# Phase 3: new split of the second modulation product between GpSimd and VectorE, with flat 384-column VectorE pieces, plus a tidy-up of names and debug switches

A Trainium2 kernel in raw Bass, reviewed for correctness before it was run.

## The reference

~~~python
import jax, jax.numpy as jnp
from jax import lax
import numpy as np
D_MODEL = 1024
BATCH = 1
SEQ = 1024
DEPTH = 1
HEAD_DIM = 64
N_HEADS = D_MODEL // HEAD_DIM
N_SB_HEADS = N_HEADS // 2
N_DSA_HEADS = N_HEADS - N_SB_HEADS
SB_WIDTH = N_SB_HEADS * HEAD_DIM
DSA_WIDTH = N_DSA_HEADS * HEAD_DIM
MIX_WIDTH = SB_WIDTH + DSA_WIDTH
KV_LORA = D_MODEL // 4
N_IDX_HEADS = 4
IDX_DIM = 64
TOPK_MAX = 256
Q_BLOCK = 128
D_FF = -(-8 * D_MODEL // (3 * 256)) * 256
RMS_EPS = 1e-6
IN_SIZES = (SB_WIDTH, SB_WIDTH, SB_WIDTH,
            DSA_WIDTH, KV_LORA,
            N_IDX_HEADS * IDX_DIM, IDX_DIM,
            N_IDX_HEADS)
IN_COLS = sum(IN_SIZES)
kernel_name = "hybrid_stickbreak_dsa_adaln_block"
def _rmsnorm(x, gain):
    xf = x.astype(jnp.float32)
    y = xf * lax.rsqrt(jnp.mean(xf * xf, axis=-1, keepdims=True) + RMS_EPS)
    return (y * gain.astype(jnp.float32)).astype(x.dtype)
def _modulate(h, shift, scale):
    return h * (1.0 + scale[:, None, :]) + shift[:, None, :]
def _alibi_slopes(n):
    return 2.0 ** (-8.0 * jnp.arange(1, n + 1, dtype=jnp.float32) / n)
def _stick_breaking_attention(q, k, v):
    B, S, H, dh = q.shape
    scale = dh ** -0.5
    outs = []
    for i in range(S // Q_BLOCK):
        q0, end = i * Q_BLOCK, (i + 1) * Q_BLOCK
        z = jnp.einsum('bthd,bshd->bhts', q[:, q0:end], k[:, :end]).astype(jnp.float32) * scale
        t_pos = q0 + jnp.arange(Q_BLOCK)[:, None]
        s_pos = jnp.arange(end)[None, :]
        causal = s_pos < t_pos
        log_1m_beta = jnp.where(causal, jax.nn.log_sigmoid(-z), 0.0)
        tail = lax.cumsum(log_1m_beta, axis=3, reverse=True) - log_1m_beta
        A = jnp.where(causal, jnp.exp(jax.nn.log_sigmoid(z) + tail), 0.0)
        outs.append(jnp.einsum('bhts,bshd->bthd', A.astype(v.dtype), v[:, :end]))
    return jnp.concatenate(outs, axis=1)
def _dsa_attention(q, k, v, q_idx, k_idx, w_idx, slopes, topk):
    B, S, H, dh = q.shape
    scale = dh ** -0.5
    idx_q_scale = IDX_DIM ** -0.5
    idx_w_scale = N_IDX_HEADS ** -0.5
    b_idx = jnp.arange(B)[:, None, None]
    s_pos = jnp.arange(S)
    def block(i):
        q0 = i * Q_BLOCK
        qb = lax.dynamic_slice_in_dim(q, q0, Q_BLOCK, axis=1)
        qib = lax.dynamic_slice_in_dim(q_idx, q0, Q_BLOCK, axis=1)
        wib = lax.dynamic_slice_in_dim(w_idx, q0, Q_BLOCK, axis=1)
        t_pos = q0 + jnp.arange(Q_BLOCK)
        causal = s_pos[None, :] <= t_pos[:, None]
        idx_logits = jnp.einsum('bthd,bsd->btsh', qib, k_idx).astype(jnp.float32) * idx_q_scale
        score = jnp.einsum('btsh,bth->bts', jax.nn.relu(idx_logits),
                           wib.astype(jnp.float32) * idx_w_scale)
        score = jnp.where(causal[None], score, -jnp.inf)
        _, sel = lax.top_k(score, topk)
        k_sel = k[b_idx, sel]
        v_sel = v[b_idx, sel]
        valid = sel <= t_pos[None, :, None]
        dist = (t_pos[None, :, None] - sel).astype(jnp.float32)
        logits = jnp.einsum('bthd,btkd->bhtk', qb, k_sel).astype(jnp.float32) * scale
        logits = logits - slopes[None, :, None, None] * dist[:, None]
        logits = jnp.where(valid[:, None], logits, -jnp.inf)
        p = jax.nn.softmax(logits, axis=-1)
        return jnp.einsum('bhtk,btkd->bthd', p.astype(v.dtype), v_sel)
    out = lax.map(block, jnp.arange(S // Q_BLOCK))
    return jnp.moveaxis(out, 0, 1).reshape(B, S, H, dh)
def _hybrid_mixer(h, w_in, kv_gain, w_uk, w_uv, sb_out_gain, dsa_out_gain, w_o, slopes, topk):
    B, S, _ = h.shape
    proj = h @ w_in
    sb_q, sb_k, sb_v, dsa_q, kv_lat, idx_q, idx_k, idx_w = jnp.split(
        proj, np.cumsum(IN_SIZES)[:-1], axis=-1)
    sb_heads = lambda t: t.reshape(B, S, N_SB_HEADS, HEAD_DIM)
    o_sb = _stick_breaking_attention(sb_heads(sb_q), sb_heads(sb_k), sb_heads(sb_v))
    kv = _rmsnorm(kv_lat, kv_gain)
    k_d = kv @ w_uk
    v_d = kv @ w_uv
    o_dsa = _dsa_attention(dsa_q.reshape(B, S, N_DSA_HEADS, HEAD_DIM), k_d, v_d,
                           idx_q.reshape(B, S, N_IDX_HEADS, IDX_DIM), idx_k, idx_w,
                           slopes, topk)
    o = jnp.concatenate([_rmsnorm(o_sb.reshape(B, S, SB_WIDTH), sb_out_gain),
                         _rmsnorm(o_dsa.reshape(B, S, DSA_WIDTH), dsa_out_gain)], axis=-1)
    return o @ w_o
def _swiglu(h, w_gate, w_up, w_down):
    return (jax.nn.silu(h @ w_gate) * (h @ w_up)) @ w_down
def setup_inputs(seed: int = 0) -> dict:
    key = jax.random.key(seed)
    ks = jax.random.split(key, 20)
    nrm = lambda k, shape, s: jax.random.normal(k, shape, jnp.float32) * s
    gain = lambda k, shape: 1.0 + nrm(k, shape, 0.02)
    L, D = DEPTH, D_MODEL
    return {
        "x": nrm(ks[0], (BATCH, SEQ, D), 1.0),
        "c": nrm(ks[1], (BATCH, D), 1.0),
        "w_mod": nrm(ks[2], (L, D, 6 * D), 0.5 * D ** -0.5),
        "b_mod": nrm(ks[3], (L, 6 * D), 0.02),
        "norm1_gain": gain(ks[4], (L, D)),
        "norm2_gain": gain(ks[5], (L, D)),
        "w_in": nrm(ks[6], (L, D, IN_COLS), D ** -0.5),
        "kv_gain": gain(ks[7], (L, KV_LORA)),
        "w_uk": nrm(ks[8], (L, KV_LORA, HEAD_DIM), KV_LORA ** -0.5),
        "w_uv": nrm(ks[9], (L, KV_LORA, HEAD_DIM), KV_LORA ** -0.5),
        "sb_out_gain": gain(ks[10], (L, SB_WIDTH)),
        "dsa_out_gain": gain(ks[11], (L, DSA_WIDTH)),
        "w_o": nrm(ks[12], (L, MIX_WIDTH, D), MIX_WIDTH ** -0.5),
        "w_gate": nrm(ks[13], (L, D, D_FF), D ** -0.5),
        "w_up": nrm(ks[14], (L, D, D_FF), D ** -0.5),
        "w_down": nrm(ks[15], (L, D_FF, D), D_FF ** -0.5),
        "w_mod_final": nrm(ks[16], (D, 2 * D), 0.5 * D ** -0.5),
        "b_mod_final": nrm(ks[17], (2 * D,), 0.02),
        "final_gain": gain(ks[18], (D,)),
    }
def reference(x, c, w_mod, b_mod, norm1_gain, norm2_gain, w_in, kv_gain, w_uk, w_uv,
              sb_out_gain, dsa_out_gain, w_o, w_gate, w_up, w_down,
              w_mod_final, b_mod_final, final_gain):
    S = x.shape[1]
    topk = min(TOPK_MAX, S // 4)
    slopes = _alibi_slopes(N_DSA_HEADS)
    c_act = jax.nn.silu(c)
    for l in range(DEPTH):
        mod = c_act @ w_mod[l] + b_mod[l]
        sh1, sc1, g1, sh2, sc2, g2 = jnp.split(mod, 6, axis=-1)
        h = _modulate(_rmsnorm(x, norm1_gain[l]), sh1, sc1)
        x = x + g1[:, None, :] * _hybrid_mixer(h, w_in[l], kv_gain[l], w_uk[l], w_uv[l],
                                               sb_out_gain[l], dsa_out_gain[l], w_o[l],
                                               slopes, topk)
        h = _modulate(_rmsnorm(x, norm2_gain[l]), sh2, sc2)
        x = x + g2[:, None, :] * _swiglu(h, w_gate[l], w_up[l], w_down[l])
    sh_f, sc_f = jnp.split(c_act @ w_mod_final + b_mod_final, 2, axis=-1)
    return _modulate(_rmsnorm(x, final_gain), sh_f, sc_f)
_drawn_inputs = setup_inputs
def setup_inputs(seed=0):
    import zlib
    import numpy as np
    out = dict(_drawn_inputs(seed))
    spreads = {}
    factors = {'norm2_gain': 8.0,
     'kv_gain': 8.0,
     'sb_out_gain': 23.408,
     'dsa_out_gain': 24.233,
     'final_gain': 8.796,
     'b_mod_final': 2.94}
    for name, (base, spread) in spreads.items():
        noise = np.random.default_rng([zlib.crc32(name.encode()), seed]).standard_normal(out[name].shape)
        drawn = base * np.exp(spread * noise) if base else spread * noise
        out[name] = __import__('jax').numpy.asarray(drawn.astype(out[name].dtype))
    for name, factor in factors.items():
        out[name] = (out[name] * factor).astype(out[name].dtype)
    return out
~~~

## The kernel before

This version passed the check below.

Parts that the change does not touch are left out, as marked.

~~~python
from contextlib import ExitStack
import concourse.bass as bass
from concourse import mybir
F32 = mybir.dt.float32
F32R = mybir.dt.float32r
I32 = mybir.dt.int32
ALU = mybir.AluOpType
ACT = mybir.ActivationFunctionType
AX = mybir.AxisListType
P = 128
SEQ = 1024
D = 1024
NT = SEQ // P
KD = D // P
HD = 64
NH = 8
NPAIR = NH // 2
KV = D // 4
NIH = 4
TOPK = 256
FF = 2816
NM = FF // P
EPS = 1e-6
BIG = 1e30
HALF = SEQ // 2
ZCLAMP = 40.0
C_SBQ, C_SBK, C_SBV, C_DQ, C_LAT = 0, 512, 1024, 1536, 2048
C_IQ = C_LAT + KV
C_IK = C_IQ + NIH * HD
IKW = HD + NIH
NACT = 3
R_BMOD, R_N1, R_N2, R_KV, R_SBG, R_DG, R_C = 0, 48, 56, 64, 66, 70, 74
NROWS = R_C + KD
def soff(i):
    return P * (i * (i + 1) // 2)
class Kit:
    def __init__(self, nc):
        self.nc, self.used = nc, []
    def sem(self, name):
        self.used.append(self.nc.alloc_semaphore(name=name))
        return self.used[-1]
    def release(self):
        self.nc.clear_and_free_semaphores(self.used)
        self.nc.all_engine_barrier()
        self.used = []
    def sems(self, name, n):
        return [self.sem(f"{name}{i}") for i in range(n)]
def sbuf(nc, ctx, name, shape, dt=F32):
    return ctx.enter_context(nc.sbuf_tensor(name, shape, dt))
def psum(nc, ctx, name, shape, dt=F32):
    return ctx.enter_context(nc.psum_tensor(name, shape, dt))
def phase0(nc, k, g, A):
    with ExitStack() as ctx:
        xt = sbuf(nc, ctx, "xt", [P, NT, D])
        wm = sbuf(nc, ctx, "wm", [P, 2, KD, 512])
        acc = sbuf(nc, ctx, "mod_acc", [P, 4, 512])
        vec = sbuf(nc, ctx, "vec", [P, P])
        junk = sbuf(nc, ctx, "sq_junk", [P, 2, D])
# ... lines 59 to 74 left out
        csil_ready = k.sem("csil_ready")
        chain = k.sem("mod_chain")
        accd = k.sem("mod_acc_done")
        modm = k.sem("mod_summed")
        mbs = k.sem("mod_biased")
# ... lines 80 to 93 left out
        with nc.Block() as block:
            @block.sync
            def _(sp):
                for src, r, n in rows:
                    sp.dma_start(vec[r:r + n, :], src.rearrange("a (r p) -> (a r) p", p=P)).then_inc(vec_loaded, 16)
                for j in range(4):
                    if j >= 2:
                        for i in range(4 * j - 8, 4 * j - 4):
                            sp.dma_start(xt[:, i, :], xb[i]).then_inc(x_loaded[i], 16)
                        sp.wait_ge(accd, j - 1)
                    sp.dma_start(wm[:, j % 2], w_mod[:, :, 512 * j:512 * j + 512]).then_inc(wm_loaded[j % 2], 16)
            @block.gpsimd
            def _(pool):
# ... lines 107 to 128 left out
            def _(act):
                act.wait_ge(cols_ready, 1)
                act.activation(g.csil[:], g.cols[:, R_C:R_C + KD], ACT.Silu).then_inc(csil_ready, 1)
                def square(i):
                    act.wait_ge(x_loaded[i], 16)
# ... lines 134 to 158 left out
            def _(pe):
                pe.wait_ge(const_ready, 2)
                pe.wait_ge(vec_loaded, 16 * len(rows))
                pe.transpose(ps_v[:, 0:NROWS], vec[0:NROWS, :], g.ident[0:NROWS, 0:NROWS]).then_inc(vecT, 1)
                def transposes(n):
# ... lines 164 to 173 left out
                for j in range(4):
                    pe.wait_ge(accd, j + 1)
                    for t in range(4):
                        m = pe.matmul(ps_m[:, 4 * j + t:4 * j + t + 1], acc[:, j, P * t:P * t + P],
                                      g.ones[:, 0:1], start=(j == 0 and t == 0), stop=True,
                                      skip_group_check=True)
# ... lines 180 to 183 left out
            def _(dve):
                for h in range(NH):
                    dve.memset(g.qscale[HD * (h % 2):HD * (h % 2) + HD, 12 + h // 2:13 + h // 2],
                                0.125 * 2.0 ** (h + 1)).then_inc(scales_set, 1)
# ... lines 188 to 193 left out
                for j in range(4):
                    dve.wait_ge(wm_loaded[j % 2], 16 * (j // 2 + 1))
                    dve.tensor_scalar(acc[:, j], wm[:, j % 2, 0], g.csil[:, 0:1], None, ALU.mult).then_inc(chain, 1)
                    for t in range(1, KD):
                        dve.wait_ge(chain, 7 * j + t)
                        dve.scalar_tensor_tensor(out=acc[:, j], in0=wm[:, j % 2, t], scalar=g.csil[:, t:t + 1],
                                                 in1=acc[:, j], op0=ALU.mult, op1=ALU.add)\
                           .then_inc(chain if t < KD - 1 else accd, 1)
                dve.wait_ge(modm, 4)
                dve.tensor_tensor(mb[:], ps_m[:, 0:16], g.cols[:, 0:16], ALU.add).then_inc(mbs, 1)
# ... lines 204 to 223 left out
def phase1(nc, k, g, A, scr):
    with ExitStack() as ctx:
# ... lines 226 to 303 left out
        with nc.Block() as block:
            @block.sync
            def _(sp):
                def load(i, n):
                    if n >= 2:
                        sp.wait_ge(wlo, i + (n - 1))
                    c = fixed[n] if n < N1 else P * (n - N1)
                    src = w_in[:, :, bass.ds(i * P + c, P)] if n >= N1 else w_in[:, :, c:c + width(n)]
                    sp.dma_start(raw[:, n % 2, :, 0:width(n)], src).then_inc(raw_loaded[n % 2], 16)
                def stack_q(n):
# ... lines 314 to 323 left out
                def store(i, n):
                    for x, (part, ready) in enumerate(((evh, hi), (evl, lo))):
                        sp.wait_ge(ready, i + (n + 1))
                        sp.dma_start(scr[bass.ds(i + (n - N1), 1), x].rearrange("a p n -> (a p) n"),
                                     part[:, n % 2].bitcast(F32)).then_inc(spill[n % 2], 16)
                load(0, 0)
# ... lines 330 to 352 left out
            def _(act):
# ... lines 354 to 394 left out
                def step(i, j):
                    evac(i, N1 + j, g.qscale[:, bass.ds(i + j, 1)])
                    e_hi(i, N1 + j, spills=base_spill[(N1 + j) % 2])
                def count(first):
# ... lines 399 to 404 left out
                BT = (3, 2)
                CT = 31 // sum(BT) * 2
# ... lines 407 to 409 left out
                for t in range(2):
                    act.wait_ge(scd, len(units) - 1 + t)
                    act.activation(rl[:, t], evf[:, (T_LAT + t) % 2], ACT.Square).then_inc(sqr, 1)
                for b in range(BT[0]):
# ... lines 414 to 508 left out
            def _(pe):
# ... lines 510 to 538 left out
                pe.wait_ge(sqr, 2)
                pe.wait_ge(rel, len(units))
                for i in range(NT):
                    for t in range(2):
# ... lines 543 to 562 left out
            def _(dve):
# ... lines 564 to 581 left out
                NB = NT - 2
# ... lines 583 to 609 left out
                done = [0]
                def then(ins):
                    ins.then_inc(sl, 1)
                    done[0] += 1
                    dve.wait_ge(sl, done[0])
# ... lines 615 to 651 left out
def phase2(nc, k, g, scr):
    GRP = [[(G, b) for b in range(4 * G + 3, -1, -1)] for G in range(2)]
    HU = sum(len(x) for x in GRP)
    NU = 2 * HU
# ... lines 656 to 664 left out
    R = 4
    ZS = 5
    with ExitStack() as ctx:
# ... lines 668 to 710 left out
        with nc.Block() as block:
            @block.sync
            def _(sp):
                scr2 = scr.rearrange("t x p n -> (t x p) n")
                def load(i, ahead, j):
                    for dst, t0, parts in ((qh, 0, (0, 0)), (ql, 0, (1, 1)), (ks, 4, (0, 1)), (vt, 8, (0, 1))):
                        for x in range(2):
                            d = dst[HD * x:HD * x + HD, j]
                            r = (2 * t0 + ahead + parts[x]) * P + HD * j
                            src = scr2[r:r + HD, :] if i is None else scr2[bass.ds(i * P + r, HD), :]
                            sp.dma_start(d if dst is vt else d.bitcast(F32), src).then_inc(loaded[j], 16)
                load(None, 0, 0)
                load(None, 0, 1)
                with sp.Fori(0, NH - 2, 2) as i:
                    for j in range(2):
                        sp.wait_ge(vd, i * HU + (HU * (j + 1) + R))
                        load(i, 2, j)
            @block.scalar
            def _(act):
                act.sem_inc(ar, ZS)
                act.preload_act_table_set("natural_log_exp_and_others")
                with act.Fori(0, NH // 2) as it:
                    def step(s):
                        if s in (0, HU):
# ... lines 735 to 761 left out
            def _(pool):
                pool.sem_inc(plr, R)
                pool.sem_inc(alr, R)
                with pool.Fori(0, NH // 2) as it:
                    for s in range(NU + 4):
                        u = s - 1
# ... lines 768 to 778 left out
            def _(dve):
                dve.sem_inc(mx, R)
                dve.sem_inc(od, 2)
                with dve.Fori(0, NH // 2) as it:
                    for s in range(-1, NU + 8):
                        u = s - 4
# ... lines 785 to 803 left out
                        if at(u) and group_end(u):
                            q = sum(group_end(x) for x in range(u))
                            j, G, b = units[u]
                            dve.wait_ge(tm, it * 4 + (q + 1))
                            dve.tensor_tensor(g.osb[HD * j:HD * j + HD, bass.ds(it, 1), HALF * G:HALF * G + HALF]
                                              .rearrange("p a n -> p (a n)"), o[0:HD, q % 2], tmp[:, q % 2],
                                              ALU.add).then_inc(od, 1)
            @block.tensor
            def _(pe):
                pe.sem_inc(v_rdy, 1)
                pe.sem_inc(cum, 5)
                pe.sem_inc(vd, R)
                with pe.Fori(0, NH // 2) as it:
                    for s in range(-1, NU + 6):
                        if s in (-1, HU - 1):
# ... lines 819 to 863 left out
def phase3(nc, k, g, A, scr, vecs):
    chunks = []
    units = []
    for j in range(2):
        for i in range(NT - 1, -1, -1):
            for c in range(0, i + 1, 4):
                chunks.append((len(units), j, i, c, min(4, i + 1 - c)))
            units.append((j, i))
    NU, NC = len(units), len(chunks)
    last_chunk = [max(q for q in range(NC) if chunks[q][0] == u) for u in range(NU)]
    TS = 4
    with ExitStack() as ctx:
# ... lines 876 to 884 left out
        tmp = sbuf(nc, ctx, "od_lo_part", [P, 2, HD])
        acc = sbuf(nc, ctx, "mod_acc_b", [P, 12, 512])
        prod = sbuf(nc, ctx, "mod_prod", [P, 2, 512])
        mb = sbuf(nc, ctx, "mb2", [P, 16])
        with ExitStack() as c:
            wm = sbuf(nc, c, "wmod_b", [P, 4, KD, 512])
        with ExitStack() as c:
            row = sbuf(nc, c, "mod_rows", [1, 5, D])
# ... lines 893 to 905 left out
        rc = k.sem("d_rsum_ready")
        f1 = k.sem("d_lo_out")
        oo = k.sem("d_o_stored")
        wm_loaded = k.sems("wmb_loaded", 4)
        row_loaded = k.sem("row_bias_loaded")
        chain = k.sem("modb_first_product")
        pr = k.sem("modb_product")
        summed = k.sem("modb_summed")
        accd = k.sem("modb_acc_done")
        accv = k.sem("modb_acc_done_dve")
        accp = k.sem("modb_acc_step_dve")
        colm = k.sem("mod2_summed")
        rowm = k.sem("row_summed")
        mbs = k.sem("mod2_biased")
        rowd = k.sem("row_ready")
        row_stored = k.sem("row_stored")
        mods = [(A["w_mod"][0], 2 * D + 512 * c) for c in range(8)] + [(A["w_mod_final"], 512 * c) for c in range(4)]
        rows = [(0, 0, 0, tr[0:1, 0]), (1, 0, 1, tr[0:1, 1]), (6, 1, 0, z[0:1, 0, HALF:]), (7, 1, 1, z[0:1, 1, 0:HALF]),
                (8, 2, 0, z[0:1, 1, HALF:]), (9, 2, 1, o[0:1, 0]), (10, 3, 0, o[0:1, 1]), (11, 3, 1, z[0:1, 0, 0:HALF])]
        STEPS = NH // 2
        NPOOL = len(mods) - NH
        def of(u):
            return [q for q in range(NC) if chunks[q][0] == u]
        with nc.Block() as block:
            @block.sync
            def _(sp):
                scr2 = scr.rearrange("t x p n -> (t x p) n")
                def load(i, row, j):
                    for x in range(2):
                        r = (12 * 2 + x) * P + HD * j + row
                        src = scr2[r:r + HD, :] if i is None else scr2[bass.ds(i * 2 * P + r, HD), :]
                        sp.dma_start(qs[HD * x:HD * x + HD, j].bitcast(F32), src).then_inc(loaded[j], 16)
                for j in range(2):
                    load(None, 0, j)
                def load_mod(c):
                    if c >= 2:
                        sp.wait_ge(accd, c - 1)
                    w, col = mods[c]
                    sp.dma_start(wm[:, c % 2], w.rearrange("(t p) n -> p t n", p=P)[:, :, col:col + 512])\
                      .then_inc(wm_loaded[c % 2], 16)
                def load_mod_dve(n):
                    if n >= 2:
                        sp.wait_ge(accv, n - 1)
                    w, col = mods[NPOOL + n]
                    sp.dma_start(wm[:, 2 + n % 2], w.rearrange("(t p) n -> p t n", p=P)[:, :, col:col + 512])\
                      .then_inc(wm_loaded[2 + n % 2], 16)
                load_mod(0)
                load_mod_dve(0)
                load_mod(1)
                load_mod_dve(1)
                for h in range(2, NH):
                    sp.wait_ge(zr, NT * (h - 1))
                    load(None, (h // 2) * 2 * P, h % 2)
                    load_mod_dve(h)
                    if h < NPOOL:
                        load_mod(h)
                sp.wait_ge(accd, NPOOL)
                for r, b in enumerate((A["b_mod"][0:1, 2 * D:3 * D], A["b_mod"][0:1, 5 * D:6 * D],
                                       A["b_mod_final"][0:D].unsqueeze(0), A["b_mod_final"][D:2 * D].unsqueeze(0),
                                       A["final_gain"].unsqueeze(0))):
                    sp.dma_start(row[:, r], b).then_inc(row_loaded, 16)
                sp.wait_ge(rowd, 10)
                sp.dma_start(vecs.rearrange("(o r) n -> o r n", o=1), row[:, 0:4]).then_inc(row_stored, 16)
                sp.wait_ge(row_stored, 16)
            @block.gpsimd
            def _(pool):
                for c in range(NPOOL):
                    pool.wait_ge(wm_loaded[c % 2], 16 * (c // 2 + 1))
                    pool.tensor_scalar(acc[:, c], wm[:, c % 2, 0], g.csil[:, 0:1], None, ALU.mult).then_inc(chain, 1)
                    for t in range(1, KD):
                        n = 7 * c + t - 1
                        if n >= 2:
                            pool.wait_ge(summed, n - 1)
                        pool.tensor_scalar(prod[:, n % 2], wm[:, c % 2, t], g.csil[:, t:t + 1], None, ALU.mult)\
                            .then_inc(pr, 1)
                        pool.wait_ge(pr, n + 1)
                        if t == 1:
                            pool.wait_ge(chain, c + 1)
                        else:
                            pool.wait_ge(summed, n)
                        ins = pool.tensor_tensor(acc[:, c], acc[:, c], prod[:, n % 2], ALU.add)
                        ins.then_inc(summed, 1)
                    pool.wait_ge(summed, 7 * c + 7)
                    pool.sem_inc(accd, 1)
            @block.scalar
            def _(act):
                act.sem_inc(ex, 2)
                with act.Fori(0, NH // 2) as it:
                    for s in range(NU + 3):
                        if s < NU:
                            j, i = units[s]
                            w = P * (i + 1)
                            act.wait_ge(tt, it * NU + (s + 3))
                            act.wait_ge(td, it * NC + (last_chunk[s - 2] + 2 if s >= 2 else 1))
                            act.activation(pe_[:, s % 2, 0:w], nl[:, s % 2, 0:w], ACT.Exp, scale=-1.0,
                                           bias=nm[:, s % 2:s % 2 + 1], accum_out=sm[:, s % 4:s % 4 + 1]).then_inc(ex, 1)
                        for q in of(s - 1):
                            w = P * chunks[q][4]
                            act.wait_ge(td, it * NC + (q + 2))
                            act.wait_ge(vd, it * NC + (q + 1))
                            act.activation(th[:, q % TS, 0:w], tr[:, q % 2, 0:w], ACT.Copy).then_inc(thr, 1)
                        u = s - 3
# ... lines 1008 to 1014 left out
            def _(dve):
# ... lines 1016 to 1018 left out
                with dve.Fori(0, NH // 2) as it:
                    for j in range(2):
                        dve.wait_ge(tt, it * NU + 2)
                        dve.tensor_copy(ns[:, j:j + 1], g.nslope[:, bass.ds(it * 2 + j, 1)]).then_inc(nsr, 1)
                    dve.wait_ge(nsr, it * 2 + 2)
                    for s in range(-1, NU + 3):
# ... lines 1025 to 1033 left out
                                                     nm[:, u % 2:u % 2 + 1]).then_inc(tt, 1)
                        for q in of(s - 1):
                            w = P * chunks[q][4]
                            dve.wait_ge(thr, it * NC + (q + 1))
                            dve.tensor_tensor(tl[:, q % TS, 0:w], tr[:, q % 2, 0:w], th[:, q % TS, 0:w].bitcast(F32),
                                              ALU.subtract).then_inc(tlr, 1)
                        u = s - 1
                        if 0 <= u < NU:
                            dve.wait_ge(ex, it * NU + (u + 3))
                            dve.wait_ge(oo, it * NU + max(1, u - 1))
                            dve.reciprocal(rs[:, u % 4:u % 4 + 1], sm[:, u % 4:u % 4 + 1]).then_inc(rc, 1)
                        u = s - 3
                        if u >= 0:
                            j, i = units[u]
                            dve.wait_ge(f1, it * NU + (u + 1))
                            dve.scalar_tensor_tensor(out=g.otok[:, i, bass.ds(it * P + HD * j, HD)], in0=o[:, u % 2, 0:HD],
                                                     scalar=rs[:, u % 4:u % 4 + 1], in1=tmp[:, u % 2], op0=ALU.mult,
                                                     op1=ALU.add).then_inc(oo, 1)
                        if 0 <= s < NU:
                            c, t = s // KD, s % KD
                            x = acc[:, bass.ds(it * 2 + NPOOL + c, 1), :].rearrange("p a n -> p (a n)")
                            if t == 0:
                                dve.wait_ge(wm_loaded[2 + c], it * 16 + 16)
                                ins = dve.tensor_scalar(x, wm[:, 2 + c, t], g.csil[:, 0:1], None, ALU.mult)
                            else:
                                dve.wait_ge(accp, it * (2 * KD - 2) + (KD - 1) * c + t)
                                ins = dve.scalar_tensor_tensor(out=x, in0=wm[:, 2 + c, t], scalar=g.csil[:, t:t + 1],
                                                               in1=x, op0=ALU.mult, op1=ALU.add)
                            ins.then_inc(accp if t < KD - 1 else accv, 1)
                dve.wait_ge(colm, 1)
                dve.tensor_tensor(mb[:], z[:, 0, 0:16], g.cols[:, 24:40], ALU.add).then_inc(mbs, 1)
                dve.wait_ge(mbs, 1)
                dve.tensor_copy(g.b2[:], mb[:, 0:8]).then_inc(mbs, 1)
                dve.scalar_tensor_tensor(out=g.a2[:], in0=mb[:, 8:16], scalar=1.0, in1=g.cols[:, R_N2:R_N2 + 8],
                                         op0=ALU.add, op1=ALU.mult).then_inc(mbs, 1)
                dve.wait_ge(row_loaded, 16 * 5)
                for n, (c, r, half, ps) in enumerate(rows):
                    x = slice(HALF * half, HALF * half + HALF)
                    dve.wait_ge(rowm, n + 1)
                    dve.tensor_tensor(row[:, r, x], ps, row[:, r, x], ALU.add).then_inc(rowd, 1)
                dve.wait_ge(rowd, len(rows))
                for half in range(2):
                    x = slice(HALF * half, HALF * half + HALF)
                    dve.scalar_tensor_tensor(out=row[:, 3, x], in0=row[:, 3, x], scalar=1.0, in1=row[:, 4, x],
                                             op0=ALU.add, op1=ALU.mult).then_inc(rowd, 1)
            @block.tensor
            def _(pe):
                pe.sem_inc(vd, TS)
                pe.sem_inc(td, 1)
                with pe.Fori(0, NH // 2) as it:
                    for s in range(-1, NU + 2):
                        u = s + 1
# ... lines 1086 to 1098 left out
                            u, j, i, c, m = chunks[q]
                            pe.wait_ge(ex, it * NU + (u + 3))
                            pe.wait_ge(tlr, it * NC + (q + 1))
                            for b in range(m):
                                last = pe.transpose(tr[:, q % 2, P * b:P * b + P],
                                                    pe_[:, u % 2, P * (c + b):P * (c + b) + P], g.ident[:])
                            last.then_inc(td, 1)
                        for q in of(s - 2):
                            u, j, i, c, m = chunks[q]
                            pe.wait_ge(tlr, it * NC + (q + 3))
                            if c == 0:
                                pe.wait_ge(oo, it * NU + (u + 1))
                            for b in range(m):
                                for part in (th, tl):
                                    last = pe.matmul(o[:, u % 2, 0:P], part[:, q % TS, P * b:P * b + P], g.vd[:, c + b],
                                                     start=(c + b == 0 and part is th), stop=(c + b == i and part is tl))
                            last.then_inc(vd, 1)
                pe.wait_ge(tt, STEPS * NU + 2)
                pe.wait_ge(tlr, STEPS * NC + 2)
                pe.wait_ge(oo, STEPS * NU + 2)
                pe.wait_ge(accd, NPOOL)
                pe.wait_ge(accv, 2)
                for n in range(16):
                    m = pe.matmul(z[:, 0, n:n + 1], acc[:, 2 + n // 4, P * (n % 4):P * (n % 4) + P], g.ones[:, 0:1],
                                  start=(n == 0), stop=True, skip_group_check=True)
                m.then_inc(colm, 1)
                pe.wait_ge(accv, NH)
                for c, r, half, ps in rows:
                    if c == len(mods) - 1:
                        pe.wait_ge(mbs, 1)
                    pe.matmul(ps, g.ones[:, 0:1], acc[:, c], start=True, stop=True).then_inc(rowm, 1)
def phase4(nc, k, g, A, vecs):
    NF = 2 * KD
    with ExitStack() as ctx:
        wl = sbuf(nc, ctx, "wo_lo", [P, KD, D], F32R)
        wh = sbuf(nc, ctx, "wo_hi", [P, KD, D], F32R)
        oh = sbuf(nc, ctx, "oT_hi", [P, KD, SEQ], F32R)
        ol = sbuf(nc, ctx, "oT_lo", [P, KD, SEQ], F32R)
        g1 = sbuf(nc, ctx, "gate1", [P, D])
        sq = sbuf(nc, ctx, "o_sq", [P, 2, HALF])
        hf = sbuf(nc, ctx, "o_full", [P, 2, HALF])
        rb = sbuf(nc, ctx, "sb_rstd", [P, HALF])
        rc = sbuf(nc, ctx, "sb_rstd_col", [P, NT])
        ss = sbuf(nc, ctx, "d_ss", [P, NT])
        ps_s = psum(nc, ctx, "ps_ss", [P, 2, HALF])
        ps_t = psum(nc, ctx, "ps_ot", [P, 2, HALF])
        ps_y = psum(nc, ctx, "ps_y", [P, 4, HALF])
        x_loaded = k.sems("x1_loaded", NT)
        wo_loaded = k.sems("wo_loaded", KD)
        g1_loaded = k.sem("gate1_loaded")
        whr = k.sem("wo_hi_ready")
        wlr = k.sem("wo_lo_ready")
        dss = k.sem("d_ss_ready")
# ... lines 1152 to 1173 left out
        with nc.Block() as block:
            @block.sync
            def _(sp):
                for t in range(KD):
                    sp.dma_start(g.x1[:, t], A["w_o"][0][P * t:P * t + P, :]).then_inc(wo_loaded[t], 16)
                sp.dma_start(g1[:], vecs[0:1, :].partition_broadcast(P)).then_inc(g1_loaded, 16)
                for i in range(NT):
                    sp.wait_ge(wlr, i + 1)
# ... lines 1182 to 1216 left out
            def _(pool):
                pool.wait_ge(dss, NT)
                pool.tensor_scalar(ss[:], ss[:], 1.0 / (NH * HD), EPS, ALU.mult, ALU.add).then_inc(dsn, 1)
                pool.wait_ge(dsn, 1)
                pool.tensor_tensor(ss[:], ss[:], g.nhalf[:], ALU.pow).then_inc(drs, 1)
# ... lines 1222 to 1275 left out
            def _(dve):
# ... lines 1277 to 1284 left out
                for h in range(2):
                    for f in range(NPAIR):
# ... lines 1287 to 1291 left out
                        if f:
                            dve.wait_ge(sqc, done)
                            ins = dve.tensor_tensor(sq[:, h], sq[:, h], rb[:], ALU.add)
                            done += 1
                            ins.then_inc(sqc, 1)
                    dve.wait_ge(sqc, done)
                    dve.sem_inc(sqd, 1)
                dve.wait_ge(sqm, 2)
                dve.tensor_scalar(rc[:], ps_s[:, 0, 0:NT], 1.0 / (NH * HD), EPS, ALU.mult, ALU.add).then_inc(svr, 1)
                for h in range(2):
                    dve.wait_ge(srs, 1)
# ... lines 1303 to 1339 left out
def phase5(nc, k, g, A, vecs, out):
    MC = 2
    NCH = NM // MC
    UN = 2 * MC
    half = lambda h: slice(HALF * h, HALF * h + HALF)
    with ExitStack() as ctx:
# ... lines 1346 to 1381 left out
        wlr = k.sem("wgu_lo_ready")
        sil = k.sem("silu_ready")
        gat = k.sem("act_full_ready")
        ahr = k.sem("act_hi_ready")
        alr = k.sem("act_lo_ready")
        dsc = k.sem("wd_scaled")
        dhr = k.sem("wd_hi_ready")
        dlr = k.sem("wd_lo_ready")
        dm = k.sem("down_summed")
        add = k.sem("down_added")
        sf = k.sem("ssf_ready")
        sfn = k.sem("ssf_scaled")
        rfr = k.sem("rstdf_ready")
        ab_loaded = k.sem("final_vectors_loaded")
        om = k.sem("out_scaled")
        od = k.sem("out_ready_dve")
        op = k.sem("out_ready_pool")
        stored = k.sem("out_stored")
        ob = out[0].rearrange("(i p) d -> i p d", p=P)
        ND = 2 * NT
        BY_POOL = (0,2,4)
        with nc.Block() as block:
            @block.sync
            def _(sp):
                w = [A[n][0].rearrange("(t p) n -> p t n", p=P) for n in ("w_gate", "w_up")]
                wd = A["w_down"][0]
                def load_gu(it, m):
                    for j in range(2):
                        x = w[j][:, :, P * m:P * m + P] if it is None else w[j][:, :, bass.ds(it * (MC * P) + P * m, P)]
                        sp.dma_start(wr[:, m, j], x).then_inc(wr_loaded[m], 16)
                def load_d(it):
                    x = wd[0:MC * P, :] if it is None else wd[bass.ds(it * (MC * P), MC * P), :]
                    sp.dma_start(dr[:], x.rearrange("(m p) n -> p m n", p=P)).then_inc(dr_loaded, 16)
                for m in range(MC):
                    load_gu(None, m)
                sp.dma_start(g2[:], vecs[1:2, :].partition_broadcast(P)).then_inc(g2_loaded, 16)
                load_d(None)
                with sp.Fori(1, NCH) as it:
                    for m in range(MC):
                        sp.wait_ge(wlr, it * MC + (m + 1))
                        load_gu(it, m)
                    sp.wait_ge(dlr, it + 1)
                    load_d(it)
                sp.wait_ge(wlr, NCH * MC + 1)
                sp.dma_start(bfin, vecs[2:3, :].partition_broadcast(P)).then_inc(ab_loaded, 16)
                sp.dma_start(afin, vecs[3:4, :].partition_broadcast(P)).then_inc(ab_loaded, 16)
                for i in range(NT):
                    if i in BY_POOL:
                        sp.wait_ge(op, BY_POOL.index(i) + 1)
                    else:
                        sp.wait_ge(od, i + 1 - sum(x < i for x in BY_POOL))
                    sp.dma_start(ob[i], g.x1[:, i]).then_inc(stored, 16)
                sp.wait_ge(stored, 16 * NT)
# ... lines 1435 to 1484 left out
            def _(pool):
# ... lines 1486 to 1504 left out
                for i in range(NT):
# ... lines 1506 to 1509 left out
                    pool.tensor_tensor(rf[:, s], ssf[:, s], g.nhalf[:, 0:1], ALU.pow).then_inc(rfr, 1)
                    if i in BY_POOL:
                        pool.wait_ge(om, i + 1)
                        pool.tensor_tensor(g.x1[:, i], g.x1[:, i], bfin, ALU.add).then_inc(op, 1)
# ... lines 1514 to 1553 left out
            def _(dve):
# ... lines 1555 to 1565 left out
                def units(it):
                    dve.wait_ge(dr_loaded, it * 16 + 16)
                    for m in range(MC):
                        ins = dve.tensor_tensor(dr[:, m], dr[:, m], g2[:], ALU.mult)
                    ins.then_inc(dsc, 1)
                    for u in range(UN):
                        m, h = u // 2, u % 2
# ... lines 1573 to 1586 left out
                def final(i):
                    dve.wait_ge(rfr, i + 1)
                    dve.scalar_tensor_tensor(out=g.x1[:, i], in0=g.x1[:, i], scalar=rf[:, i:i + 1], in1=afin,
                                             op0=ALU.mult, op1=ALU.mult).then_inc(om, 1)
                    if i not in BY_POOL:
                        dve.wait_ge(om, i + 1)
                        dve.tensor_tensor(g.x1[:, i], g.x1[:, i], bfin, ALU.add).then_inc(od, 1)
                with dve.Fori(0, NCH - 1) as it:
                    units(it)
                    for n in range(ND):
                        add_down(it, n)
                units(NCH - 1)
                dve.wait_ge(ab_loaded, 32)
                LAG = 1
                for i in range(NT + LAG):
                    if i < NT:
                        for c in range(2):
                            add_down(NCH - 1, 2 * i + c)
                    if i >= LAG:
                        final(i - LAG)
class Names:
    pass
def emit(nc, A, out, upto=9):
    with ExitStack() as ctx:
        k = Kit(nc)
        scr = nc.dram_tensor("scr_qkv", [16, 2, P, SEQ], F32, kind="Internal").ap()
        vecs = nc.dram_tensor("scr_vectors", [4, D], F32, kind="Internal").ap()
        g = Names()
        g.ident = sbuf(nc, ctx, "ident", [P, P])
        g.ones = sbuf(nc, ctx, "ones", [P, P])
        g.nhalf = sbuf(nc, ctx, "nhalf", [P, NT])
        g.cols = sbuf(nc, ctx, "cols", [P, P])
        g.csil = sbuf(nc, ctx, "csil", [P, KD])
        g.a2 = sbuf(nc, ctx, "a2", [P, KD])
        g.b2 = sbuf(nc, ctx, "b2", [P, KD])
        g.ss2 = sbuf(nc, ctx, "ss2", [P, NT])
        with ExitStack() as co:
            with ExitStack() as c03:
                g.bigid = sbuf(nc, c03, "big_ident", [P, P], F32R)
                g.tneg_f = sbuf(nc, c03, "tneg_f", [P, P])
                g.tneg = sbuf(nc, c03, "tneg", [P, P], F32R)
                g.nneg = sbuf(nc, c03, "nneg", [P, P], F32R)
                g.qscale = sbuf(nc, c03, "qscale", [P, 16])
                g.nslope = sbuf(nc, c03, "nslope", [P, NH])
                g.a1 = sbuf(nc, c03, "a1", [P, KD])
                g.b1 = sbuf(nc, c03, "b1", [P, KD])
                g.wtok = sbuf(nc, c03, "wtok", [P, NT, NIH])
                g.rkv = sbuf(nc, c03, "rkv", [P, NT])
                g.dist = sbuf(nc, c03, "dist", [P, SEQ])
                g.score = sbuf(nc, c03, "score", [P, soff(NT)])
                g.kdh = sbuf(nc, c03, "kdh", [P, SEQ], F32R)
                g.kdl = sbuf(nc, c03, "kdl", [P, SEQ], F32R)
                g.vd = sbuf(nc, c03, "vd", [P, NT, P], F32R)
                with ExitStack() as c01:
                    g.hTh = sbuf(nc, c01, "hTh", [P, KD, SEQ], F32R)
                    g.hTl = sbuf(nc, c01, "hTl", [P, KD, SEQ], F32R)
                    with ExitStack() as c0:
                        g.dist_i = sbuf(nc, c0, "dist_i", [P, SEQ], I32)
                        phase0(nc, k, g, A)
                    if upto >= 1:
                        phase1(nc, k, g, A, scr)
                k.release()
                g.osb = co.enter_context(nc.sbuf_tensor("o_sbT", [P, NPAIR, SEQ], F32, side="right"))
                g.otok = co.enter_context(nc.sbuf_tensor("o_dtok", [P, NT, NH * HD], F32, side="right"))
                if upto >= 2:
                    phase2(nc, k, g, scr)
                if upto >= 3:
                    phase3(nc, k, g, A, scr, vecs)
            k.release()
            g.x1 = sbuf(nc, ctx, "x1", [P, NT, D])
            if upto >= 4:
                phase4(nc, k, g, A, vecs)
        if upto >= 5:
            phase5(nc, k, g, A, vecs, out)
        k.release()
_INS = ["x", "c", "w_mod", "b_mod", "norm1_gain", "norm2_gain", "w_in", "kv_gain", "w_uk", "w_uv", "sb_out_gain",
        "dsa_out_gain", "w_o", "w_gate", "w_up", "w_down", "w_mod_final", "b_mod_final", "final_gain"]
_OUTS = [((1, SEQ, D), "float32")]
def kernel(**inputs):
    import numpy as _np
    import concourse.bacc as _bacc
    from concourse import mybir as _mybir
    from concourse.bass_utils import run_bass_kernel_spmd as _run
    nc = _bacc.Bacc("TRN2", target_bir_lowering=False, num_devices=1)
    arrays, args = {}, {}
    for name in _INS:
        a = _np.ascontiguousarray(inputs[name])
        arrays[f"in_{name}_dram"] = a
        args[name] = nc.dram_tensor(f"in_{name}_dram", a.shape, _mybir.dt.from_np(a.dtype), kind="ExternalInput").ap()
    out = nc.dram_tensor("out_0_dram", _OUTS[0][0], _mybir.dt.float32, kind="ExternalOutput").ap()
    emit(nc, args, out)
    r = _run(nc, [arrays], core_ids=[0])
    return r.results[0]["out_0_dram"]
~~~

## The change

The modulation product that runs beside the sparse attention covers twelve 512-column chunks. GpSimd used to take four and VectorE eight; now each takes six, so VectorE, which also carries the softmax work, has less to do. VectorE keeps its eight slots, one per head, and processes 384 columns in each, addressed through a flat view of `acc`. VectorE now owns the chunks that feed `a2` and `b2`, so TensorE waits for VectorE before the column sums and for GpSimd only before the row sums. The `upto` switch and an unused constant go, and the semaphore helper is renamed.

~~~diff
--- before.py
+++ after.py
@@ -32,9 +32,9 @@
 R_BMOD, R_N1, R_N2, R_KV, R_SBG, R_DG, R_C = 0, 48, 56, 64, 66, 70, 74
 NROWS = R_C + KD
 def soff(i):
     return P * (i * (i + 1) // 2)
-class Kit:
+class Sems:
     def __init__(self, nc):
         self.nc, self.used = nc, []
     def sem(self, name):
         self.used.append(self.nc.alloc_semaphore(name=name))
@@ -922,9 +922,12 @@
         mods = [(A["w_mod"][0], 2 * D + 512 * c) for c in range(8)] + [(A["w_mod_final"], 512 * c) for c in range(4)]
         rows = [(0, 0, 0, tr[0:1, 0]), (1, 0, 1, tr[0:1, 1]), (6, 1, 0, z[0:1, 0, HALF:]), (7, 1, 1, z[0:1, 1, 0:HALF]),
                 (8, 2, 0, z[0:1, 1, HALF:]), (9, 2, 1, o[0:1, 0]), (10, 3, 0, o[0:1, 1]), (11, 3, 1, z[0:1, 0, 0:HALF])]
         STEPS = NH // 2
-        NPOOL = len(mods) - NH
+        NPOOL = len(mods) // 2
+        NVEC = len(mods) - NPOOL
+        VW = 512 * NVEC // NH
+        accf = acc[:].rearrange("p c n -> p (c n)")
         def of(u):
             return [q for q in range(NC) if chunks[q][0] == u]
         with nc.Block() as block:
             @block.sync
@@ -939,16 +942,16 @@
                     load(None, 0, j)
                 def load_mod(c):
                     if c >= 2:
                         sp.wait_ge(accd, c - 1)
-                    w, col = mods[c]
+                    w, col = mods[NVEC + c]
                     sp.dma_start(wm[:, c % 2], w.rearrange("(t p) n -> p t n", p=P)[:, :, col:col + 512])\
                       .then_inc(wm_loaded[c % 2], 16)
                 def load_mod_dve(n):
                     if n >= 2:
                         sp.wait_ge(accv, n - 1)
-                    w, col = mods[NPOOL + n]
-                    sp.dma_start(wm[:, 2 + n % 2], w.rearrange("(t p) n -> p t n", p=P)[:, :, col:col + 512])\
+                    w, col = mods[0][0], mods[0][1] + VW * n
+                    sp.dma_start(wm[:, 2 + n % 2, :, 0:VW], w.rearrange("(t p) n -> p t n", p=P)[:, :, col:col + VW])\
                       .then_inc(wm_loaded[2 + n % 2], 16)
                 load_mod(0)
                 load_mod_dve(0)
                 load_mod(1)
@@ -970,9 +973,9 @@
             @block.gpsimd
             def _(pool):
                 for c in range(NPOOL):
                     pool.wait_ge(wm_loaded[c % 2], 16 * (c // 2 + 1))
-                    pool.tensor_scalar(acc[:, c], wm[:, c % 2, 0], g.csil[:, 0:1], None, ALU.mult).then_inc(chain, 1)
+                    pool.tensor_scalar(acc[:, NVEC + c], wm[:, c % 2, 0], g.csil[:, 0:1], None, ALU.mult).then_inc(chain, 1)
                     for t in range(1, KD):
                         n = 7 * c + t - 1
                         if n >= 2:
                             pool.wait_ge(summed, n - 1)
@@ -982,10 +985,10 @@
                         if t == 1:
                             pool.wait_ge(chain, c + 1)
                         else:
                             pool.wait_ge(summed, n)
-                        ins = pool.tensor_tensor(acc[:, c], acc[:, c], prod[:, n % 2], ALU.add)
-                        ins.then_inc(summed, 1)
+                        pool.tensor_tensor(acc[:, NVEC + c], acc[:, NVEC + c], prod[:, n % 2], ALU.add)\
+                            .then_inc(summed, 1)
                     pool.wait_ge(summed, 7 * c + 7)
                     pool.sem_inc(accd, 1)
             @block.scalar
             def _(act):
@@ -1050,15 +1053,15 @@
                                                      scalar=rs[:, u % 4:u % 4 + 1], in1=tmp[:, u % 2], op0=ALU.mult,
                                                      op1=ALU.add).then_inc(oo, 1)
                         if 0 <= s < NU:
                             c, t = s // KD, s % KD
-                            x = acc[:, bass.ds(it * 2 + NPOOL + c, 1), :].rearrange("p a n -> p (a n)")
+                            x = accf[:, bass.ds(it * (2 * VW) + VW * c, VW)]
                             if t == 0:
                                 dve.wait_ge(wm_loaded[2 + c], it * 16 + 16)
-                                ins = dve.tensor_scalar(x, wm[:, 2 + c, t], g.csil[:, 0:1], None, ALU.mult)
+                                ins = dve.tensor_scalar(x, wm[:, 2 + c, t, 0:VW], g.csil[:, 0:1], None, ALU.mult)
                             else:
                                 dve.wait_ge(accp, it * (2 * KD - 2) + (KD - 1) * c + t)
-                                ins = dve.scalar_tensor_tensor(out=x, in0=wm[:, 2 + c, t], scalar=g.csil[:, t:t + 1],
+                                ins = dve.scalar_tensor_tensor(out=x, in0=wm[:, 2 + c, t, 0:VW], scalar=g.csil[:, t:t + 1],
                                                                in1=x, op0=ALU.mult, op1=ALU.add)
                             ins.then_inc(accp if t < KD - 1 else accv, 1)
                 dve.wait_ge(colm, 1)
                 dve.tensor_tensor(mb[:], z[:, 0, 0:16], g.cols[:, 24:40], ALU.add).then_inc(mbs, 1)
@@ -1115,21 +1118,19 @@
                             last.then_inc(vd, 1)
                 pe.wait_ge(tt, STEPS * NU + 2)
                 pe.wait_ge(tlr, STEPS * NC + 2)
                 pe.wait_ge(oo, STEPS * NU + 2)
-                pe.wait_ge(accd, NPOOL)
-                pe.wait_ge(accv, 2)
+                pe.wait_ge(accv, NH)
                 for n in range(16):
                     m = pe.matmul(z[:, 0, n:n + 1], acc[:, 2 + n // 4, P * (n % 4):P * (n % 4) + P], g.ones[:, 0:1],
                                   start=(n == 0), stop=True, skip_group_check=True)
                 m.then_inc(colm, 1)
-                pe.wait_ge(accv, NH)
+                pe.wait_ge(accd, NPOOL)
                 for c, r, half, ps in rows:
                     if c == len(mods) - 1:
                         pe.wait_ge(mbs, 1)
                     pe.matmul(ps, g.ones[:, 0:1], acc[:, c], start=True, stop=True).then_inc(rowm, 1)
 def phase4(nc, k, g, A, vecs):
-    NF = 2 * KD
     with ExitStack() as ctx:
         wl = sbuf(nc, ctx, "wo_lo", [P, KD, D], F32R)
         wh = sbuf(nc, ctx, "wo_hi", [P, KD, D], F32R)
         oh = sbuf(nc, ctx, "oT_hi", [P, KD, SEQ], F32R)
@@ -1398,9 +1399,9 @@
         op = k.sem("out_ready_pool")
         stored = k.sem("out_stored")
         ob = out[0].rearrange("(i p) d -> i p d", p=P)
         ND = 2 * NT
-        BY_POOL = (0,2,4)
+        BY_POOL = (0, 2, 4)
         with nc.Block() as block:
             @block.sync
             def _(sp):
                 w = [A[n][0].rearrange("(t p) n -> p t n", p=P) for n in ("w_gate", "w_up")]
@@ -1605,11 +1606,11 @@
                     if i >= LAG:
                         final(i - LAG)
 class Names:
     pass
-def emit(nc, A, out, upto=9):
+def emit(nc, A, out):
     with ExitStack() as ctx:
-        k = Kit(nc)
+        k = Sems(nc)
         scr = nc.dram_tensor("scr_qkv", [16, 2, P, SEQ], F32, kind="Internal").ap()
         vecs = nc.dram_tensor("scr_vectors", [4, D], F32, kind="Internal").ap()
         g = Names()
         g.ident = sbuf(nc, ctx, "ident", [P, P])
@@ -1642,23 +1643,18 @@
                     g.hTl = sbuf(nc, c01, "hTl", [P, KD, SEQ], F32R)
                     with ExitStack() as c0:
                         g.dist_i = sbuf(nc, c0, "dist_i", [P, SEQ], I32)
                         phase0(nc, k, g, A)
-                    if upto >= 1:
-                        phase1(nc, k, g, A, scr)
+                    phase1(nc, k, g, A, scr)
                 k.release()
                 g.osb = co.enter_context(nc.sbuf_tensor("o_sbT", [P, NPAIR, SEQ], F32, side="right"))
                 g.otok = co.enter_context(nc.sbuf_tensor("o_dtok", [P, NT, NH * HD], F32, side="right"))
-                if upto >= 2:
-                    phase2(nc, k, g, scr)
-                if upto >= 3:
-                    phase3(nc, k, g, A, scr, vecs)
+                phase2(nc, k, g, scr)
+                phase3(nc, k, g, A, scr, vecs)
             k.release()
             g.x1 = sbuf(nc, ctx, "x1", [P, NT, D])
-            if upto >= 4:
-                phase4(nc, k, g, A, vecs)
-        if upto >= 5:
-            phase5(nc, k, g, A, vecs, out)
+            phase4(nc, k, g, A, vecs)
+        phase5(nc, k, g, A, vecs, out)
         k.release()
 _INS = ["x", "c", "w_mod", "b_mod", "norm1_gain", "norm2_gain", "w_in", "kv_gain", "w_uk", "w_uv", "sb_out_gain",
         "dsa_out_gain", "w_o", "w_gate", "w_up", "w_down", "w_mod_final", "b_mod_final", "final_gain"]
 _OUTS = [((1, SEQ, D), "float32")]
~~~

## The check

The check is the build for the chip, then a run in the instruction-level simulator with its race detector on. The run must end, and the outputs must be finite and agree with the reference within bounds. The ways it can end:

A. it passes
B. a data race: two accesses to the same memory (SBUF, PSUM or DRAM) that nothing orders, a PSUM bank conflict among them
C. a semaphore race: a wait that different increments can meet, or an increment or clear that is not ordered with a wait and can change what the wait sees
D. deadlock or hang: instructions wait on each other for ever, whether the build finds the cycle, the simulator stops, or the run times out
E. NaN or inf turns up in an output or on the way
F. wrong values: finite, but they differ from the reference by more than the check allows
G. a read of memory that was never written or still holds another tile's data, or an access out of bounds
H. the build refuses the kernel: no space, an operand or instruction that the hardware rules do not allow, or a check of the builder such as low-precision accumulation
I. the chip stops the program with an error

## The review, before the run

**Coverage of columns.** `NPOOL = 6`, `NVEC = 6` and `VW = 512*6//8 = 384`.
- VectorE piece n loads `w_mod` columns 2048+384n, so n = 0..7 covers 2048..5119. These are exactly chunks 0..5, all in `mods[0][0]`, so no piece crosses into `w_mod_final`.
- It writes `accf` at `it*768 + 384*c`. The last piece ends at 3·768+384+384 = 3072 = 6·512, so there is no overlap and no gap.
- GpSimd loads `mods[NVEC + c]` and writes `acc[:, NVEC + c]`, chunks 6..11. The two engines' parts of `acc` are disjoint.

**Consumers.** The 16 column matmuls read `acc[:, 2 + n // 4]`, chunks 2..5, now all from VectorE. `pe.wait_ge(accv, NH)` needs all eight pieces. Waiting for only two, as before, would now be too early, and that wait was raised. The rows read chunks 0 and 1 (VectorE, covered) and 6..11 (GpSimd), after `pe.wait_ge(accd, NPOOL)` with 6. The `b_mod` columns 24:40 still match sh2 and sc2.

**VectorE semaphores.**
- `accp` gets 7 per piece and 14 per trip. The wait `it*14 + 7c + t` fits.
- `accv` gets one per piece, 8 in all.
- `wm_loaded[2+c]` waits for `it*16+16`, and piece n = 2·it+c is load number it+1 on that semaphore.
- `load_mod_dve(n)` waits for `accv >= n-1`, so piece n-2 has finished with the slot. Only one DMA is ever in flight on each semaphore.

**GpSimd semaphores.**
- Loads c = 0..5 are all issued: 0 and 1 up front, then 2..5 by `if h < NPOOL`.
- Load c waits for `accd >= c-1`, and GpSimd waits for `16*(c//2+1)`, at most 48. Three loads per slot give 48.
- `summed` ends at 42, and the `prod` slots are guarded by `summed >= n-1` across chunk borders.

**Deadlock.** SP now waits at h = 4 and h = 5 for `accd` 3 and 4 before it can load heads 5 and 6. GpSimd in this phase waits only on its own loads and counters, and those loads are already issued. SP can be delayed but never held in a cycle. `accv >= h-1` needs work only on heads already loaded.

**Shared space of `row` and `wm`.** This is the place that deserves the least trust in the visible code. `row` is allocated after `wm` is released. It takes 20480 bytes, while one `wm` slot is 16384, so it covers slot 0 and 4096 bytes of slot 1. Both are GpSimd slots. SP waits for `accd >= NPOOL`, now 6, before loading `row`. That follows the last GpSimd read and, through `wm_loaded`, the last load. VectorE's slots start at 32768 and are untouched.

**PSUM.** The column sums no longer wait for GpSimd, but `z` is protected by `tt`, not by `accd`. The last row returns to the column sums' bank only after `mbs`. The other rows use other banks, so the bank-collision rule in the Trainium skill's "PSUM — Partial Sum Buffer" is kept while VectorE reads `z[:, 0, 0:16]`.

**Shapes and reads.**
- The DMA destination `wm[:, 2 + n % 2, :, 0:VW]` is [128, 8, 384], like its source.
- VectorE reads only `0:VW`, so the unloaded 128 columns are never touched.
- `accf` merges contiguous dimensions. A dynamic slice on the free dimension is already used for `g.otok`, and register multiples that are not powers of two already occur (`it * NC`, NC = 24).

**Numerics.** Both engines work in fp32 and only the assignment of chunks moves.

**Tidy-up.** `Kit` appears elsewhere only in `emit`, which was changed with it. `upto` defaulted to 9, so every phase already ran. `NF` is used in no shown line of phase 4. A use in an omitted line would be a NameError at build, and this is the one point that cannot be closed from the text.

Chances: A 89%, B 2%, C 1%, D 1%, E 0.5%, F 2%, G 1%, H 3%, I 0.5%.

Forecast: A

## The result

The version passed the check.

## Which parts matter

Each of these was run through the same check:

- the change without its part at lines 943 to 950 (from `w, col = mods[c]`) of the kernel before: was refused by the build ("IndexError: list index out of range /   line 1652, in emit: phase3(nc, k, g, A, scr, vecs) /   line 933, in phase3: @block.sync")
- the change without its part at lines 974 to 1060 (from `pool.tensor_scalar(acc[:, c], wm[:, c % 2, 0], g.csil[:, 0:1], None, A`) of the kernel before: was refused by the build ("IndexError: For AP AP { tensor: Py(0x7f441813bec0), offset: Int(0), ap: BoxedI64Pairs([[6144, 128], [512, 12], [1, 512]]), const_val: None, runtime_checks: RuntimeChecks(None), dep_tracking_offset: None }, index DynSlice(start=RuntimeValue(val=BinaryOp(left=RuntimeValue(val=BinaryOp(left=RuntimeValue(val=RegisterHandles(handles=(RegisterHandle(name="DVE_DVE___fori_4042_i_snap_4045", engine=DVE),)), min_val=0, max_val=3, guaranteed_mod_val=0, out_of_modulus=1), right=RuntimeValue(val=2, min_val=2, max_val=2, guaranteed_mod_val=0, out_of_modulus=2), op=mul")
- the change without its part at lines 1119 to 1125 (from `pe.wait_ge(accd, NPOOL)`) of the kernel before: passed the check

## Why

**The split covers every column once.** `NPOOL = len(mods) // 2` is 6, `NVEC` is 6 and `VW` is 384. VectorE loads columns `mods[0][1] + VW * n`, so eight pieces cover 3072 columns, which is exactly chunks 0 to 5 of `w_mod`. It writes `accf[:, bass.ds(it * (2 * VW) + VW * c, VW)]`, and the last piece ends at 2304 + 384 + 384 = 3072. GpSimd starts there, at `acc[:, NVEC + c]`, so the two engines write disjoint parts of `acc`.

**Load and compute indices must move with `NPOOL`.** Two runs with a part left out show this.
- With the old load indices, `mods[NPOOL + n]` reaches `mods[12]` at n = 6 in a list of twelve. The build stopped with "IndexError: list index out of range".
- With the old compute part, `bass.ds(it * 2 + NPOOL + c, 1)` reaches 3·2 + 6 + 0 = 12, past the last chunk, 11. The build refused that access pattern with an IndexError as well.

Neither run reached the simulator, so they show that the parts depend on each other and nothing about values.

**Reuse of the VectorE slots.** `load_mod_dve(n)` waits for `accv` to reach n − 1, so piece n − 2 has left the slot. VectorE waits for `it * 16 + 16` on `wm_loaded[2 + c]`, one load per slot per trip. Within a piece, the `accp` wait at `it * 14 + 7c + t` orders each read of `x` after the step before it. The piece length changed from 512 to 384, but the number of steps did not, so these counts stay right.

**Reuse of the GpSimd slots.** Loads c = 0 and 1 come first, and `if h < NPOOL` issues loads 2 to 5. `load_mod(c)` waits for `accd >= c - 1`. GpSimd waits in this phase only on its own loads and counters, so SP's longer wait cannot close a cycle.

**`row` over `wm`.** `row` is allocated after `wm` is released. SP loads it only after `sp.wait_ge(accd, NPOOL)`, now 6. A literal 4 left there could have let the bias rows land on weights that GpSimd was still reading (not run).

**The waits before TensorE's sums.** The column sums read `acc[:, 2 + n // 4]`, chunks 2 to 5, now written by VectorE's pieces 2 to 7. The new `pe.wait_ge(accv, NH)` covers them directly. The run with the old waits, `accd` then `accv >= 2`, also passed, so with that order of waits the raised count was not needed to pass the check.

A likely cover is the line just above, `pe.wait_ge(oo, STEPS * NU + 2)`. The visible code gives `oo` 16 increments per trip, 64 in all. The extra 2 must come from lines left out, and if the seed is exactly 2, this wait needs the last increment. VectorE issues that one at s = 18 of the last trip, while the last step of the last piece is at s = 15, earlier in the same engine's stream. If the hidden seed of `tlr` is also exactly 2, `pe.wait_ge(tlr, STEPS * NC + 2)` would do the same, since VectorE's last `tlr` increment comes at s = 16 of the last trip.

The row sums read chunks 0, 1 and 6 to 11. They come after both `accv >= NH` and `accd >= NPOOL`, in the shown version and in the run with the old waits.

**Not settled.** No run removes every wait that could cover chunks 2 to 5, so the role of `oo` and `tlr` is an inference. No timing is shown, so whether the new split is faster is open. The distance of the outputs from the allowed bounds is not shown either.

## On a chip

No chip run is shown, so timing on hardware stays open. The Trainium skill's page "SBUF — State Buffer" says a VectorE instruction with two SBUF inputs and a GpSimd instruction that reads SBUF contend for a shared port, the second to issue waiting until the first finishes, so with GpSimd now taking six chunks beside VectorE's `scalar_tensor_tensor`, the gain from the split cannot be read from a pass in the simulator.

## The review in hindsight

The forecast of A was right. The deciding steps were the column count, which ends VectorE's pieces at 3072 where GpSimd's chunks begin, and the counts of `accd`, `accv` and `wm_loaded` over all loads.

One step claimed too much: "Waiting for only two, as before, would now be too early, and that wait was raised." It looked at the `accv` count alone. The run with the old waits passed. The line above, `pe.wait_ge(oo, STEPS * NU + 2)`, already appears to require a VectorE instruction issued after the last piece, at s = 18 against s = 15. Asking which other wait on the same engine TensorE had already met would have shown that the raised count is a clearer statement of the dependence and probably a redundant one.

The review left one point open, a use of `NF` in an omitted line. The pass closes it as far as the build goes: no such use stopped it.

## What to carry to other kernels

When work is moved between two engines by changing one constant, recompute each list index and register-held slice that uses the constant at its largest value; here both stale forms ran past the end at index 12 and the build refused them. Before calling a semaphore count too low, look for another wait already met by the same reader on a later instruction of the same compute engine. Finding one explains a pass and is no reason to drop the direct wait. Leaving the raised wait out and passing showed that in this check the count alone did not decide the ordering.
